# A change to a kernel

A Trainium2 kernel in raw Bass. Each change is traced through the code before it is run; then its result is given, and at the end why.

## The inputs

From the reference program:

~~~python
D_MODEL = 1024
BATCH = 1
SEQ = 128
DEPTH = 2
DEC_BATCH = 1
DEC_SEQ = 256
PAST_LEN = 128
GRID_W = 64
N_EVEN = (DEPTH + 1) // 2
N_ODD = DEPTH // 2
ROPE_THETA = 10000.0
Q_BLOCK = 128
EPS = 1e-6
DN_ALPHA = (2 * DEPTH) ** 0.25
DN_BETA = (8 * DEPTH) ** -0.25
H_A = 4
D_A = 64
H_B = 8
B_NOPE = 64
B_ROPE = 32
B_V = 64
B_QRANK = 256
B_KVRANK = 128
H_C = 8
G_C = 2
D_C = 64
H_D = 8
D_D = 64
NA_ROWS = 8
NA_COLS = 16
PEER_HEADS = 8
PEER_KEYS = 128
PEER_EXPERTS = PEER_KEYS * PEER_KEYS
PEER_DKEY = 256
PEER_TOPK = 16
PEER_CHUNK = 128
EVEN_SIZES = (H_A * 2 * D_A, H_A * 2 * D_A, H_A * 2 * D_A, B_QRANK, B_KVRANK, B_ROPE)
ODD_SIZES = (H_C * D_C, G_C * D_C, G_C * D_C, H_D * D_D, H_D * D_D, H_D * D_D)
EVEN_IN = 3 * H_A * 2 * D_A + B_QRANK + B_KVRANK + B_ROPE
ODD_IN = H_C * D_C + 2 * G_C * D_C + 3 * H_D * D_D
EVEN_MIX = H_A * 2 * D_A + H_B * B_V
ODD_MIX = H_C * D_C + H_D * D_D
kernel_name = 'hybrid_diffusion_prefix_step'
~~~

The reference program's inputs, by name, type and shape:

~~~text
x_prompt: float32 [1, 128, 1024]
x_sample: float32 [1, 256, 1024]
cache_a_k: float32 [1, 1, 128, 4, 2, 64]
cache_a_v: float32 [1, 1, 128, 4, 128]
cache_b_ckv: float32 [1, 1, 128, 128]
cache_b_kr: float32 [1, 1, 128, 32]
cache_c_k: float32 [1, 1, 128, 2, 64]
cache_c_v: float32 [1, 1, 128, 2, 64]
cache_d_k: float32 [1, 1, 128, 8, 64]
cache_d_v: float32 [1, 1, 128, 8, 64]
c: float32 [1, 1024]
c_ctx: float32 [1024]
w_mod: float32 [2, 1024, 6144]
b_mod: float32 [2, 6144]
ln1_g: float32 [2, 1024]
ln1_b: float32 [2, 1024]
ln2_g: float32 [2, 1024]
ln2_b: float32 [2, 1024]
ev_w_in: float32 [1, 1024, 1952]
ev_lam_q1: float32 [1, 64]
ev_lam_k1: float32 [1, 64]
ev_lam_q2: float32 [1, 64]
ev_lam_k2: float32 [1, 64]
ev_g_sub: float32 [1, 128]
ev_g_cq: float32 [1, 256]
ev_w_uq: float32 [1, 256, 768]
ev_g_ckv: float32 [1, 128]
ev_w_ukv: float32 [1, 128, 1024]
ev_w_out: float32 [1, 1024, 1024]
od_w_in: float32 [1, 1024, 2304]
od_g_qn: float32 [1, 64]
od_g_kn: float32 [1, 64]
od_rpb: float32 [1, 8, 15, 31]
od_w_out: float32 [1, 1024, 1024]
pk_w_q: float32 [2, 1024, 2048]
pk_k1: float32 [2, 128, 128]
pk_k2: float32 [2, 128, 128]
pk_u: float32 [2, 16384, 1024]
pk_v: float32 [2, 16384, 1024]
~~~

## The kernel

This version passes the check below. Parts that the changes do not touch are left out, as marked.

~~~python
from contextlib import ExitStack
import concourse.bass as bass
from concourse import mybir
F32 = mybir.dt.float32
U32 = mybir.dt.uint32
F32R = mybir.dt.float32r
F16 = mybir.dt.float16
ALU = mybir.AluOpType
ACT = mybir.ActivationFunctionType
AX = mybir.AxisListType
P = 128
D = 1024
KC = D // P
NT = 3
TOK = NT * P
# ... lines 16 to 20 left out
RING = 4
HEADS = 8
TOPK = 16
KEYS = 128
STOK = TOK - P
QUARTER = 32
PIECE = 8
PIECES = STOK // PIECE
SPILL = 64
# ... lines 30 to 35 left out
GLS = 4
# ... lines 37 to 41 left out
MODS = LAYERS * 6 * KC
# ... lines 43 to 56 left out
A_KT = A_QT + 8 * TOK
A_P = A_KT + 8 * 512
A_PT = A_P + 2 * TOK
A_TMP = A_PT + 2 * TOK
A_TAB = A_TMP + 2048
A_MROW = A_TAB + T_N
A_N = A_MROW + 2 * 512
A_BIAS, A_SC = A_QR, A_QR + 4096
SLAB = 44096
Q_G = SLAB - KEYS * STOK
S_HI = 29760
Q_S = Q_G
Q_V = Q_S + NT * 16 * 128
Q_I = Q_V + NT * 16 * 16
Q_IF = Q_I + NT * 16 * 16
Q_TV = Q_IF + NT * 16 * 16
Q_TP = Q_TV + NT * 128
Q_AB = Q_TP + NT * 128
Q_ABF = Q_AB + 2 * NT * 128
Q_EQ = Q_ABF + 2 * NT * 128
Q_ID = Q_EQ + 2048
Q_QS = Q_ID + 3 * NT * 128
Q_W32 = Q_QS
Q_KEYS = Q_QS + 2 * TOK
assert Q_KEYS + 2 * KEYS <= A_TAB and A_N <= S_HI
OA_N = KEYS * PIECE // 2
Q_HFS = 0
Q_HP = Q_HFS + KC * STOK
Q_GL = Q_HP + D
Q_SEL = Q_GL + GLS * STOK
Q_ROWS = Q_SEL + 5 * P
Q_HFP = Q_ROWS
Q_OA = Q_ROWS
Q_OB = Q_OA + 4 * OA_N
Q_IOT = Q_OB + 2 * OA_N
Q_IOE = Q_IOT + OA_N
Q_IT = Q_IOE + KEYS // 2
Q_SW = Q_IT + 2 * STOK
Q_RING = Q_G - ROWS * D
assert Q_SW + STOK <= Q_RING + FULL * D and Q_ROWS <= Q_RING
# ... lines 97 to 102 stand in the diff
    **dict.fromkeys(("gt_ps", "gt_evicted"), [4, 4, 4, 4]),
    **dict.fromkeys(("h_act", "h_dve", "xhi_act", "xlo_dve", "xlo_pool"), [3, 3, 3, 3]),
    **dict.fromkeys(("var", "std", "factors", "centred"), [3, 3, 3, 3]),
    **dict.fromkeys(("qk_ps",), [8, 16, 5, 8]),
    **dict.fromkeys(("qkT_dve",), [4, 8, 3, 4]),
    **dict.fromkeys(("qkT_act",), [4, 8, 2, 4]),
    **dict.fromkeys(("sc_ps", "p_ready", "pT_ready", "pT_ps", "o_ps", "o_ready", "mx"), [24, 24, 24, 24]),
# ... lines 110 to 115 stand in the diff
    **dict.fromkeys(("s_ps", "qs_ready"), [16, 16]),
    **dict.fromkeys(("s_ready",), [12, 12]),
    **dict.fromkeys(("pr_evicted",), [12, 15]),
    **dict.fromkeys(("o_turned", "oT_hi", "oT_ready"), [6, 6]),
    **dict.fromkeys(("it_ready", "pick_ps"), [3, 3]),
    **dict.fromkeys(("picked",), [1, 1]),
    **dict.fromkeys(("tv_ready", "tv_exp"), [2, 2]),
}
def since(name, n):
    return sum(SIGNALS[name][:n])
def build(nc, a):
    ctx = ExitStack()
    with ctx:
        sems = {}
        def sem(name):
            if name not in sems:
                sems[name] = ctx.enter_context(nc.semaphore(name))
            return sems[name]
        def sb(name, n):
            return ctx.enter_context(nc.sbuf_tensor(name, [P, n], F32))
        ring = sb("ring", RING * 1024)
        slab_at = nc.sbuf_base
        arena = sb("arena", SLAB)
        X = sb("x", 3 * D)
        def sbr(name, n):
            return ctx.enter_context(nc.sbuf_tensor(name, [P, n], F32R))
        def in_slab(name, first, n):
            return nc.alloc_sbuf_tensor_at(name, [P, n], F32R, offset=slab_at + 4 * first)
        ring_hi, ring_lo = (in_slab(name, S_HI + RING * 1024 * i, RING * 1024) for i, name in
# ... lines 145 to 150 stand in the diff
        bmod = sb("bmod", MODS)
        cT = sb("cT", 16)
        lncol = sb("lncol", 64)
        cs = sb("cs", KC * 32)
        pick = sb("pick", 2)
        stat = sb("stat", 3 * 12)
        mv = sb("mv", 6)
        rstd = sb("rstd", 3)
        nmean = sb("nmean", 3)
        nm = sb("nm", 24)
        nms = sb("nms", 24)
        rs = sb("rs", 24)
        rr = sb("rr", 24)
        lam = sb("lam", 6)
        ss = sb("ss", 32)
        ss2 = sb("ss2", 32)
        ps = ctx.enter_context(nc.psum_tensor("ps", [P, 8, 512], F32))
        def ar(off, n):
            return arena[:, off:off + n]
        uq_w, ukv_w, ckvT = ar(A_KT, 1536), ar(A_KT + 1536, 1024), ar(A_KT + 2560, 512)
        cqT = ar(A_P, 2 * TOK)
        ident = const[:, C_ID:C_ID + 128]
        iota = const[:, C_IOTA:C_IOTA + 128]
        ones = const[:, C_ONES:C_ONES + 128]
        Xv = X[:, :].rearrange("p (t d) -> p t d", t=NT)
# ... lines 176 to 181 stand in the diff
            return HFS[:, k:kn, P * t - P:P * t] if t else HFP[:, k:kn, :]
        xh = x_hi[:, :].rearrange("p (k t) -> p k t", k=KC)
        xl = x_lo[:, :].rearrange("p (k t) -> p k t", k=KC)
        modv = mod[:, :].rearrange("p (c l j k) -> p l j k c", c=2, l=LAYERS, j=6)
        def gate_room(n):
            return ar(Q_GT if n % 2 else A_GT, 2 * D).rearrange("p (c d) -> p c d", c=2)
        def norm_room(n):
            return ar(Q_LN if n % 2 else A_LN, 2 * D)
        def diag_room(n, c):
            return work_room(n) if c == 0 else ar(Q_DIAG if n % 2 else A_DIAG, D)
        def work_room(n):
            return ar(Q_WORK if n % 2 else A_WORK, D)
        def f32(x):
            return x.bitcast(F32)
        slot = [ring[:, n * 1024:(n + 1) * 1024] for n in range(RING)]
        slot_hi = [ring_hi[:, n * 1024:(n + 1) * 1024] for n in range(RING)]
        slot_lo = [ring_lo[:, n * 1024:(n + 1) * 1024] for n in range(RING)]
        GL = ar(Q_GL, GLS * STOK).rearrange("p (s t) -> p s t", s=GLS)
        SW = ar(Q_SW, STOK)
        HP = ar(Q_HP, D)
        HSEL, GATEP, WSEL = (ar(Q_SEL + P * i, P) for i in range(3))
        ROWU, ROWV = (ar(Q_SEL + P * i, P).bitcast(U32) for i in (3, 4))
        row = [ar(Q_RING + D * i, D) for i in range(ROWS)]
        OA = ar(Q_OA, 4 * OA_N).bitcast(F16).rearrange("p (b j e t) -> p b j e t", b=2, j=2, e=KEYS)
        OB = ar(Q_OB, 2 * OA_N).bitcast(F16).rearrange("p (b t e) -> p b t e", b=2, t=PIECE)
        IOE = ar(Q_IOE, KEYS // 2).bitcast(F16)
        G = ar(Q_G, KEYS * STOK).rearrange("p (e t) -> p e t", e=KEYS)
        PR = ar(A_PR, 3 * 2304).rearrange("p (t n) -> p t n", t=NT)
        QR = ar(A_QR, 3 * 768).rearrange("p (t n) -> p t n", t=NT)
        KR = ar(A_KR, 4 * 768).rearrange("p (b h n) -> p b h n", b=4, h=8)
        VR = ar(A_VR, 4 * 512).rearrange("p (b n) -> p b n", b=4)
        CA = ar(A_CA, 1024).rearrange("p (j n) -> p j n", j=2)
        CB = ar(A_CB, 256)
        QT = ar(A_QT, 8 * TOK).rearrange("p (j t) -> p j t", j=8)
        KT = ar(A_KT, 8 * 512).rearrange("p (j t) -> p j t", j=8)
        PB = ar(A_P, 2 * TOK).rearrange("p (j t) -> p j t", j=2)
        PT = ar(A_PT, 2 * TOK).rearrange("p (j t) -> p j t", j=2)
        TAB = ar(A_TAB, T_N)
        def out_rows(l, t, c, n):
            if c < 512:
# ... lines 222 to 225 left out
        IOT = ar(Q_IOT, OA_N).bitcast(F16).rearrange("p (e t) -> p e t", e=KEYS)
        IT16 = ar(Q_IT, 2 * STOK).bitcast(F16).rearrange("p (q t) -> p q t", q=4)
        MROW = ar(A_MROW, 1024).rearrange("p (i n) -> p i n", i=2)
        ktab = ar(Q_KEYS, 2 * KEYS)
        lq = lambda j: ar(A_TMP + 256 + 64 * j, 64)
        start, size, total = {}, {}, 0
        for l in range(LAYERS):
            for stage, chunks in ((("in", l), 4 * -(-IN_W[l] // 512)),
                                  *((m, 4 * MOD_STAGES[m][1]) for m in (("mod_b", "mod_c"), ("mod_d",))[l]),
                                  (("out", l), 8), (("q", l), 16), (("uv", l), 2 * KEYS)):
                start[stage], size[stage] = total, chunks
                total += chunks
        def turn_of(c):
            return c // RING + 1
        raw = set()
        for l in range(LAYERS):
            c0 = start["uv", l]
            raw.update(range(c0, c0 + 2 * KEYS))
# ... lines 244 to 251 left out
        def u_chunk(l, b):
            c0 = start["uv", l]
            return c0 + b if b < SPILL else c0 + 128 if b == SPILL else c0 + 129 + 2 * (b - SPILL - 1)
        def v_chunk(l, b):
            c0 = start["uv", l]
            return c0 + SPILL + (b + GLS) % SPILL if b < SPILL else c0 + 255 if b == KEYS - 1 else c0 + 130 + 2 * (b - SPILL)
# ... lines 258 to 261 left out
        MIDDLE = [(b - GLS) % SPILL for b in range(SPILL)]
# ... lines 263 to 267 left out
        def wait_loaded(engine, c):
            engine.wait_ge(loaded(c % RING), 16 * turn_of(c))
# ... lines 270 to 280 left out
        def used(pos):
            return sem(f"slot_used{pos}")
# ... lines 283 to 328 left out
        gl_dram = nc.dram_tensor("gelu_half", (SPILL, P, STOK), F32, kind="Internal").ap()
        block = ctx.enter_context(nc.Block())
        @block.sync
        def _(sp):
            def load(c, src):
# ... lines 334 to 336 left out
                elif c - RING in raw:
                    sp.wait_ge(used(pos), turn_of(c - RING))
                else:
                    sp.wait_ge(lo_done(pos), split_turn(c - RING))
                sp.dma_start(slot[pos], src).then_inc(loaded(pos), 16)
# ... lines 342 to 353 left out
            for l in range(LAYERS):
# ... lines 355 to 369 left out
                def fetch(b):
                    sp.wait_ge(sem(f"gl_stored{b % GLS}"), 16 * (SPILL // GLS - 1) * (l + 1))
                    sp.dma_start(GL[:, b % GLS, :], gl_dram[b]).then_inc(sem(f"gl_loaded{b % GLS}"), 16)
                src_of = {u_chunk(l, b): u[b] for b in range(KEYS)}
                src_of.update({v_chunk(l, b): v[b] for b in range(KEYS)})
# ... lines 375 to 377 left out
                for b in range(SPILL):
                    load(c0 + b + RING, src_of[c0 + b + RING])
                    if b < SPILL - GLS:
                        store(b)
                for i in range(SPILL):
                    load(c0 + SPILL + RING + i, src_of[c0 + SPILL + RING + i])
                    if i < SPILL - GLS:
                        fetch(MIDDLE[i + GLS])
# ... lines 386 to 388 left out
        def _(pool):
# ... lines 390 to 401 left out
            def low(c):
                pos = c % RING
                pool.wait_ge(hi_done(pos), split_turn(c))
                pool.tensor_tensor(slot_lo[pos], slot[pos], f32(slot_hi[pos]), ALU.subtract
# ... lines 406 to 412 left out
            def features(n):
                for t in range(NT):
                    pool.wait_ge(sem("xhi_act"), since("xhi_act", n) + t + 1)
                    r = slice(P * t, P * t + P)
                    pool.tensor_tensor(xl[:, XLO:, r], modulated(n, XLO, KC, t), f32(xh[:, XLO:, r]), ALU.subtract
# ... lines 418 to 423 left out
            def last_bias(t):
                pool.wait_ge(sem("scaled"), t + 1)
                pool.tensor_tensor(Xv[:, t, :], Xv[:, t, :], norm_room(3)[:, D:2 * D], ALU.add
                                   ).then_inc(sem("y_ready"), 1)
            def gather(l, r):
                at = row_slot[r]
                if at in row_slot[:r]:
                    last = max(i for i in range(r) if row_slot[i] == at)
# ... lines 432 to 434 left out
                pool.indirect_dma_start(row[at], None, table, bass.IndirectOffsetOnAxis(where[:, k:k + 1], axis=0)
                                        ).then_inc(sem(f"row_in{at}"), 16)
            def experts(l):
                c0 = start["uv", l]
                pool.wait_ge(sem("p_rows"), l + 1)
                for r in range(2 * P):
                    if r == EARLY_DOTS:
                        pool.wait_ge(sem("g_ps"), since("g_ps", l) + PIECES)
                    if r == 200:
                        pool.wait_ge(sem("w_ready"), since("w_ready", l) + QUARTER)
                        norm_rows(2 * l + 1)
                    gather(l, r)
                split(c0 + 2 * KEYS, c0 + 2 * KEYS + RING)
# ... lines 448 to 501 left out
        def _(pe):
            mm = pe.matmul
            pe.wait_ge(sem("silu_ready"), 1)
            def parts(out, x, y, first, last, check=False):
                mm(out, x[0], y[0], start=first, stop=False, skip_group_check=check)
                mm(out, x[0], y[1], start=False, stop=False, skip_group_check=check)
                return mm(out, x[1], y[0], start=False, stop=last, skip_group_check=check)
# ... lines 509 to 517 left out
            def mod_products(g, n, w):
                for j in range(4):
                    k = 4 * (n % 2) + j
                    r = slice(256 * (n // 2), 256 * (n // 2) + 256)
# ... lines 522 to 544 left out
            def mod_chunk(stage, n):
# ... lines 546 to 550 left out
                mod_products(g, q, slot[c % RING]).then_inc(used(c % RING), 1)
# ... lines 552 to 555 left out
            def project(stage, width, columns, between=None):
                groups = (width + 511) // 512
                def share(g, q, t):
                    n = in_width(stage[1], g) if stage[0] == "in" else 512
                    pos = (start[stage] + 4 * g + q) % RING
                    r = slice(P * t, P * t + P)
                    for k in range(2):
                        w = slice(512 * k, 512 * k + n)
                        ins = parts(ps[:, t + 3 * (g % 2), 0:n], (xh[:, 2 * q + k, r], xl[:, 2 * q + k, r]),
                                    (slot_hi[pos][:, w], slot_lo[pos][:, w]), q == 0 and k == 0, q == 3 and k == 1)
                    return ins
                for g in range(groups):
# ... lines 568 to 571 left out
                    if g == 0 and stage[0] == "in":
                        for tiles in ((0, 1), (2,)):
                            for q in range(4):
# ... lines 575 to 580 left out
                                if t == NT - 1:
                                    ins.then_inc(used((c + q) % RING), 1)
                    elif g < groups - 1:
                        for q in range(4):
# ... lines 585 to 591 left out
                            ins.then_inc(used((c + q) % RING), 1)
                    else:
                        for t in range(NT):
                            bank_free(t)
                            for q in range(4):
# ... lines 597 to 599 left out
                                if t == NT - 1:
                                    ins.then_inc(used((c + q) % RING), 1)
# ... lines 602 to 608 left out
            def columns_of(c, out, first=0):
                pos = c % RING
                pe.wait_ge(lo_done(pos), split_turn(c))
                for k in range(KC):
                    r = slice(P * k, P * k + P)
                    ins = parts(out, (slot_hi[pos][:, r], slot_lo[pos][:, r]), (xh[:, k, first:], xl[:, k, first:]),
                                k == 0, k == KC - 1)
                ins.then_inc(used(pos), 1)
# ... lines 617 to 704 left out
                    ins.then_inc(sem("hp_ps"), 1)
            def retrieve(l):
                pe.wait_ge(sem("keys_in"), 16 * (l + 1))
                for c in range(17):
                    if c < 16:
                        if c >= 2:
                            pe.wait_ge(sem("qs_ready"), since("qs_ready", l) + c - 1)
                        columns_of(start["q", l] + c, ps[:, 6 + c % 2, 0:TOK])
                    if c >= 1:
                        m = c - 1
                        pe.wait_ge(sem("qs_ready"), since("qs_ready", l) + m + 1)
                        if m == 4:
                            pe.wait_ge(sem("hp_ready"), since("hp_ready", l) + 2)
                        if m % 4 == 0 and m >= 8:
                            pe.wait_ge(sem("s_ready"), since("s_ready", l) + NT * (m // 4 - 1))
                        for t in range(NT):
                            ins = mm(ps[:, t + 3 * (m // 4 % 2), P * (m % 4):P * (m % 4) + P],
                                     ar(Q_QS, 2 * TOK)[:, TOK * (m % 2) + P * t:TOK * (m % 2) + P * t + P],
                                     ktab[:, KEYS * (m % 2):KEYS * (m % 2) + KEYS], start=True, stop=True)
                        ins.then_inc(sem("s_ps"), 1)
            def picks(l):
                pe.wait_ge(sem("s_ready"), since("s_ready", l) + 12)
                pe.wait_ge(sem("picked"), since("picked", l) + 1)
                for q in range(3):
                    for t in range(1, NT):
                        ins = pe.transpose(ps[:, 3 + q, P * t - P:P * t],
                                           ar(Q_ID, 9 * 128)[:, 128 * (NT * q + t):128 * (NT * q + t) + 128], ident)
                    ins.then_inc(sem("pick_ps"), 1)
            def experts(l):
                at = {name: since(name, l) for name in ("gelu", "w_ready", "g_ready", "oh_ready")}
                def build(p):
                    pe.wait_ge(sem("oh_ready"), at["oh_ready"] + p + 1)
                    if p >= 2:
                        pe.wait_ge(sem("g_ready"), at["g_ready"] + p - 1)
                    for t in range(PIECE):
                        for j in range(2):
                            ins = mm(ps[:, 2 * (p % 2) + t // 4, P * (t % 4):P * (t % 4) + P], OA[:, p % 2, j, :, t],
                                     OB[:, p % 2, t, :], start=(j == 0), stop=(j == 1))
                    ins.then_inc(sem("g_ps"), 1)
                def hidden(b):
# ... lines 745 to 750 stand in the diff
                                 start=(k == 0), stop=(k == KC - 1))
                    ins.then_inc(used(c % RING), 1)
                def outer(b):
                    c = v_chunk(l, b)
                    wait_loaded(pe, c)
                    pe.wait_ge(sem("w_ready"), at["w_ready"] + (b + 1 if b >= SPILL else MIDDLE.index(b) + 1))
                    for t in range(1, NT):
                        for q in range(2):
                            ins = mm(ps[:, t + 3 * q, :], GL[:, b % GLS, P * t - P:P * t],
                                     slot[c % RING][:, 512 * q:512 * q + 512], start=(b == MIDDLE[0]), stop=(b == KEYS - 1),
                                     skip_group_check=True)
                    ins.then_inc(used(c % RING), 1)
                for b in range(PLAIN):
                    hidden(b)
                picks(l)
                for b in range(PLAIN, SPILL):
                    hidden(b)
                    for p in pieces_of(b):
                        build(p)
                pe.wait_ge(sem("it_ready"), since("it_ready", l) + 3)
                pe.wait_ge(sem("g_ready"), at["g_ready"] + PIECES)
                for b in MIDDLE:
                    outer(b)
                hidden(SPILL)
                for b in range(SPILL, KEYS):
                    if b + 1 < KEYS:
                        hidden(b + 1)
                    m = b - KEYS + 4
                    if m >= 0:
                        if m:
                            pe.wait_ge(sem("gt_evicted"), since("gt_evicted", 2 * l + 1) + m)
                        gate(2 * l + 1, m // 2, m % 2, 0)
                    outer(b)
            for l in range(LAYERS):
                n = 2 * l
                if l:
                    turn("h_turned", lambda t, c: Xv[:, t, c:c + P], lambda t: wait_centred(n - 1, t))
                project(("in", l), IN_W[l], lambda t: wait_h(n, t))
                if l == 0:
                    for m in range(4):
# ... lines 791 to 815 left out
                project(("out", l), D, lambda t: pe.wait_ge(sem("oT_ready"), since("oT_ready", l) + 2 * t + 2),
# ... lines 817 to 823 left out
        def _(act):
            fn = act.activation
            act.wait_ge(sem("cT_in"), 16)
            csv = cs[:, :].rearrange("p (k r) -> p k r", k=KC)[:, :, 0:2]
            ctv = cT[:, :].rearrange("p (k c) -> p k c", k=KC)
            act.wait_ge(sem("pad_set"), 1)
            fn(csv, ctv, ACT.Exp, scale=-1.0).then_inc(sem("silu_exp"), 1)
            def mod_rows(g):
                if g >= 2:
                    act.wait_ge(sem("mod_turned"), g - 1)
                fn(MROW[:, g % 2, :], ps[:, 6 + g % 2, :], ACT.Copy).then_inc(sem("mod_rows"), 1)
# ... lines 835 to 838 left out
            fn(lam[:, 2:4], lam[:, 0:2], ACT.Exp).then_inc(sem("lam_exp"), 1)
            def high(c):
                pos = c % RING
                wait_loaded(act, c)
                fn(slot_hi[pos], slot[pos], ACT.Copy).then_inc(hi_done(pos), 1)
            def done(c):
                act.wait_ge(used(c % RING), turn_of(c))
# ... lines 846 to 856 left out
            def feature_half(n, t):
                l, w = n // 2, n % 2
                act.wait_ge(sem("h_turned"), since("h_turned", n) + 2 * t + 2)
                for k in range(4, KC):
                    ins = fn(modulated(n, k, k + 1, t)[:, 0, :], ps[:, t + 3, P * k - 512:P * k - 512 + P], ACT.Identity,
# ... lines 862 to 864 left out
            def feature_high(n, t):
                act.wait_ge(sem("h_act"), since("h_act", n) + t + 1)
                act.wait_ge(sem("h_dve"), since("h_dve", n) + t + 1)
                fn(xh[:, :, P * t:P * t + P], modulated(n, 0, KC, t), ACT.Copy).then_inc(sem("xhi_act"), 1)
            def gate_row(n, m, bank):
                act.wait_ge(sem("gt_ps"), since("gt_ps", n) + m + 1)
                fn(gate_room(n)[:, m // 2, 512 * (m % 2):512 * (m % 2) + 512], ps[:, bank, :], ACT.Copy
                   ).then_inc(sem("gt_evicted"), 1)
            def attention(l, g, mods=None):
                d, nq, nk, _, scale = group(l, g)
                for n in range(1, nq + nk, 2):
                    act.wait_ge(sem("qk_ps"), since("qk_ps", 2 * l + g) + n + 1)
                    if n < nq:
                        fn(QT[0:d, n, :], ps[0:d, 6 + n % 2, 0:TOK], ACT.Copy).then_inc(sem("qkT_act"), 1)
# ... lines 879 to 881 left out
                    else:
                        fn(KT[0:d, n - nq, :], ps[0:d, 6 + n % 2, :], ACT.Copy).then_inc(sem("qkT_act"), 1)
                biased = l == 1 and g == 1
                for n in range(PAIRS + 1):
                    if n < PAIRS:
                        for i in (2 * n, 2 * n + 1):
# ... lines 888 to 891 left out
                                act.wait_ge(sem("pT_ps"), since("pT_ps", 2 * l + g) + i - 1)
                            in_sb = biased and t > 0
                            src = SC[:, i % 2, 0:kn] if in_sb else ps[:, i % 2, 0:kn]
                            fn(PB[:, i % 2, 0:kn], src, ACT.Exp, bias=nms[:, i:i + 1], scale=1.0 if in_sb else scale,
                               accum_out=rs[:, i:i + 1]).then_inc(sem("p_ready"), 1)
                    if n:
                        for m in (2 * n - 2, 2 * n - 1):
                            j, t = job(l, g, m)
                            kn = P if t == 0 else TOK
                            act.wait_ge(sem("pT_ps"), since("pT_ps", 2 * l + g) + m + 1)
                            if m >= 2:
                                act.wait_ge(sem("o_ps"), since("o_ps", 2 * l + g) + m - 1)
                            fn(PT[:, m % 2, 0:kn], ps[:, 2 + m % 2, 0:kn], ACT.Copy).then_inc(sem("pT_ready"), 1)
                            if mods:
                                mod_done(mods[0], mods[1] + m)
                    if (l, g) == (0, 1) and n == 5:
                        root(ss2[:, 0:12], ss[:, 0:12], 1 / 128, "sub_ss", "sub_root", NT)
            def root(dst, src, scale, wait, done, pieces=1):
                act.wait_ge(sem(wait), pieces)
                fn(dst, src, ACT.Sqrt, scale=scale, bias=epsc).then_inc(sem(done), 1)
            def queries(l):
                for q in range(2):
                    act.wait_ge(sem("hp_ps"), since("hp_ps", l) + q + 1)
                    fn(HP[:, 512 * q:512 * q + 512], ps[:, 4 + q, :], ACT.Copy).then_inc(sem("hp_ready"), 1)
                for c in range(17):
                    if c < 16:
                        g = start["q", l] + c
                        act.wait_ge(used(g % RING), turn_of(g))
                        if c >= 2:
                            act.wait_ge(sem("s_ps"), since("s_ps", l) + c - 1)
                        fn(ar(Q_QS, 2 * TOK)[:, TOK * (c % 2):TOK * (c % 2) + TOK], ps[:, 6 + c % 2, 0:TOK],
                           ACT.Copy).then_inc(sem("qs_ready"), 1)
                        done(g)
                    if c >= 1 and c % 4 == 0:
                        cg = c // 4 - 1
                        act.wait_ge(sem("s_ps"), since("s_ps", l) + 4 * cg + 4)
                        for t in range(NT):
                            o = Q_S + t * 2048 + 512 * cg
                            fn(ar(o, 512), ps[:, t + 3 * (cg % 2), :], ACT.Copy
                               ).then_inc(sem("s_ready"), 1)
# ... lines 932 to 939 stand in the diff
                        c = start["uv", l] + 2 * SPILL - GLS + b - SPILL if b < SPILL + GLS else v_chunk(l, b - GLS)
                        act.wait_ge(used(c % RING), turn_of(c))
                    fn(GL[:, b % GLS, :], ps[:, 6 + b % 2, 0:STOK], ACT.Gelu).then_inc(sem("gelu"), 1)
                def part(p):
                    act.wait_ge(sem("g_ps"), at["g_ps"] + p + 1)
                    for h in range(2):
                        col = PIECE * p + 4 * h
                        ins = fn(G[:, :, col:col + 4],
                                 ps[:, 2 * (p % 2) + h, :].rearrange("p (t e) -> p e t", t=4), ACT.Copy)
                    ins.then_inc(sem("g_ready"), 1)
                def exponents(i, first, n):
                    act.wait_ge(sem("tv_ready"), since("tv_ready", l) + i + 1)
                    fn(ar(Q_TV + first, n), ar(Q_TV + first, n), ACT.Exp).then_inc(sem("tv_exp"), 1)
                for b in range(SPILL):
                    gelu(b)
                    if b == 12:
                        exponents(0, 0, P)
                    if b == 29:
                        exponents(1, P, STOK)
                    if b == PLAIN - 1:
                        for q in range(3):
                            act.wait_ge(sem("pick_ps"), since("pick_ps", l) + q + 1)
                            fn(IT16[:, q, :] if q < 2 else SW, ps[:, 3 + q, 0:STOK], ACT.Copy,
                               scale=1.0 if q < 2 else G_SCALE).then_inc(sem("it_ready"), 1)
# ... lines 964 to 972 stand in the diff
                        act.wait_ge(sem("p_dots"), l + 1)
                        fn(WSEL, HSEL, ACT.Gelu).then_inc(sem("p_gelu"), 1)
                    m = b - KEYS + 4
                    if m >= 0:
                        gate_row(2 * l + 1, m, 0)
                for c in range(start["uv", l] + 2 * KEYS - RING, start["uv", l] + 2 * KEYS - 2):
                    done(c)
            epsc = lam[:, 5:6]
            def deviation(n, t):
                act.wait_ge(sem("var"), since("var", n) + t + 1)
                fn(rstd[:, t:t + 1], mv[:, 2 * t + 1:2 * t + 2], ACT.Sqrt, bias=epsc).then_inc(sem("std"), 1)
            def normalize(n, t):
                deviation(n, t)
                act.wait_ge(sem("factors"), since("factors", n) + t + 1)
                fn(Xv[:, t, :], Xv[:, t, :], ACT.Identity, scale=rstd[:, t:t + 1], bias=nmean[:, t:t + 1]
                   ).then_inc(sem("centred"), 1)
            high(0)
            wait_features(0)
            feature_half(0, 0)
            feature_half(0, 1)
            feature_high(0, 0)
            high(1)
            feature_high(0, 1)
            feature_half(0, 2)
            feature_high(0, 2)
            high(2)
            high(3)
            for l in range(LAYERS):
                n = 2 * l
                for g in range((IN_W[l] + 511) // 512):
                    w = in_width(l, g)
                    last = g == (IN_W[l] + 511) // 512 - 1
                    if not last:
                        for q in range(4):
                            done(start["in", l] + 4 * g + q)
                    if l == 0 and g == 1:
                        root(ss2[:, 0:3], ss[:, 0:3], 1 / 256, "cq_ss", "cq_root")
                        root(ss2[:, 3:6], ss[:, 3:6], 1 / 128, "ckv_ss", "ckv_root")
                    for t in range(NT):
                        if last and t < NT - 1:
                            act.wait_ge(sem("rows_ps"), since("rows_ps", n) + t + 1)
                        elif last:
                            c = start["in", l] + 4 * g + 3
                            act.wait_ge(used(c % RING), turn_of(c))
                        fn(PR[:, t, 512 * g:512 * g + w], ps[:, t + 3 * (g % 2), 0:w], ACT.Copy
# ... lines 1018 to 1023 left out
                if l == 0:
                    for m in range(4):
                        mod_done("mod_b", m)
                    for k in range(2):
                        act.wait_ge(sem("c_ps"), k + 1)
                        fn(cqT[:, TOK * k:TOK * k + TOK], ps[:, k, 0:TOK], ACT.Copy).then_inc(sem("cT_ready"), 1)
                    act.wait_ge(sem("c_ps"), 3)
                    fn(ckvT[:, :], ps[:, 2, :], ACT.Copy).then_inc(sem("cT_ready"), 1)
                    m = 0
                    for t in range(NT):
                        for q in range(2):
                            act.wait_ge(sem("up_ps"), m + 1)
                            w = 512 - 256 * q
                            fn(QR[:, t, 512 * q:512 * q + w], ps[:, 4 + m % 4, 0:w], ACT.Copy
                               ).then_inc(sem("up_ready"), 1)
                            m += 1
                    for b in range(4):
                        for q in range(2):
                            act.wait_ge(sem("up_ps"), m + 1)
                            kv = ps[:, 4 + m % 4, :].rearrange("p (h j n) -> p h j n", h=4, j=2)
                            fn(KR[:, b, 4 * q:4 * q + 4, 0:64], kv[:, :, 0, :], ACT.Copy)
                            fn(VR[:, b, 256 * q:256 * q + 256].rearrange("p (h n) -> p h n", h=4), kv[:, :, 1, :],
                               ACT.Copy).then_inc(sem("up_ready"), 1)
# ... lines 1047 to 1052 left out
                for b in range(6):
                    act.wait_ge(sem("o_turned"), since("o_turned", l) + b + 1)
                    t, q = b // 2, b % 2
                    fn(xh[:, 4 * q:4 * q + 4, P * t:P * t + P], ps[:, t + 3 * q, :].rearrange("p (k n) -> p k n", k=4),
                       ACT.Copy).then_inc(sem("oT_hi"), 1)
# ... lines 1058 to 1079 left out
                if l == 0:
                    done(start["uv", l] + 2 * KEYS - 2)
                    wait_features(n + 2)
                    feature_half(n + 2, 0)
                    done(start["uv", l] + 2 * KEYS - 1)
# ... lines 1085 to 1095 left out
        def _(dve):
# ... lines 1097 to 1105 left out
            csv = cs[:, :].rearrange("p (k r) -> p k r", k=KC)[:, :, 0:2]
            ctv = cT[:, :].rearrange("p (k c) -> p k c", k=KC)
# ... lines 1108 to 1114 left out
            for at in range(KC, MODS, 3 * KC):
                link(ts(bmod[:, at:at + KC], bmod[:, at:at + KC], 1.0, None, ALU.add))
# ... lines 1117 to 1129 left out
            link(tt(lam[:, 4:5], lam[:, 3:4], lam[:, 2:3], ALU.subtract))
            link(ts(lam[:, 4:5], lam[:, 4:5], -LAM_INIT, None, ALU.add))
            link(ts(rows[:, R_SUB:R_SUB + 128], rows[:, R_SUB:R_SUB + 128], 1.0 - LAM_INIT, None, ALU.mult))
            def combined(n):
                l, w = n // 2, n % 2
                g, b = (lncol[:, 16 * (n - 1) + 8 * i:16 * (n - 1) + 8 * i + 8].unsqueeze(2).to_broadcast([P, KC, 2])
                        for i in range(2))
                scale, shift = modv[:, l, 3 * w + 1], modv[:, l, 3 * w]
                tmp = ss2[:, 0:2 * KC].rearrange("p (k c) -> p k c", k=KC)
# ... lines 1139 to 1142 left out
            def features(n):
# ... lines 1144 to 1154 left out
                def low(t):
                    r = slice(P * t, P * t + P)
                    dve.wait_ge(sem("xhi_act"), since("xhi_act", n) + t + 1)
                    tt(xl[:, 0:XLO, r], modulated(n, 0, XLO, t), f32(xh[:, 0:XLO, r]), ALU.subtract
# ... lines 1159 to 1175 left out
            def diagonals(n):
                l, w = n // 2, n % 2
                for c in range(2):
                    tt(diag_room(n, c).rearrange("p (k n) -> p k n", k=KC),
                       ident.unsqueeze(1).to_broadcast([P, KC, P]),
                       modv[:, l, 3 * w + 2, :, c:c + 1].to_broadcast([P, KC, P]), ALU.mult
                       ).then_inc(sem("diag"), 1)
            def out_columns(l):
                for b in range(6):
                    dve.wait_ge(sem("oT_hi"), since("oT_hi", l) + b + 1)
                    t, q = b // 2, b % 2
                    r = slice(P * t, P * t + P)
                    tt(xl[:, 4 * q:4 * q + 4, r], ps[:, t + 3 * q, :].rearrange("p (k n) -> p k n", k=4),
                       f32(xh[:, 4 * q:4 * q + 4, r]), ALU.subtract).then_inc(sem("oT_ready"), 1)
            def norm(n):
# ... lines 1191 to 1194 left out
                def residual(t):
                    sampled = n % 2 == 0 or t > 0
                    if n % 2:
                        if t:
                            c = v_chunk(n // 2, KEYS - 1)
                            dve.wait_ge(used(c % RING), turn_of(c))
                    else:
                        c = start["out", n // 2]
                        if t == 0:
                            dve.wait_ge(used((c + 3) % RING), turn_of(c + 3))
                        if t < NT - 1:
                            dve.wait_ge(sem("rows_ps"), since("rows_ps", n + 1) + t + 1)
                        else:
                            dve.wait_ge(used((c + 7) % RING), turn_of(c + 7))
# ... lines 1209 to 1258 left out
            def prep0():
                dve.wait_ge(sem("pr_evicted"), since("pr_evicted", 0) + 3)
                dve.wait_ge(sem("table_in"), 16)
                for at, w, off, r, name in ((N_CQ, 256, 0, R_CQ, "cq"), (N_CKV, 128, 3, R_CKV, "ckv")):
                    x = PR[:, :, at:at + w]
# ... lines 1264 to 1267 left out
                for at, w, off, r, name in ((N_CQ, 256, 0, R_CQ, "cq"), (N_CKV, 128, 3, R_CKV, "ckv")):
                    x = PR[:, :, at:at + w]
# ... lines 1270 to 1326 left out
            def attention(l, g, mods=None):
# ... lines 1328 to 1343 left out
                for n in range(PAIRS + 2):
# ... lines 1345 to 1360 left out
                    if n >= 2:
                        r = slice(2 * n - 4, 2 * n - 2)
# ... lines 1363 to 1386 left out
            def retrieve(l):
# ... lines 1388 to 1390 left out
                dve.tensor_copy(IOT, iota.unsqueeze(2).to_broadcast([P, KEYS, PIECE]))
# ... lines 1392 to 1421 left out
                def winners(first, last):
# ... lines 1423 to 1429 left out
                    m = slice(HEADS * first, HEADS * last)
                    link(dve.tensor_copy(ss[:, m], Tf[:, m, 0]))
                    tt(Tf[:, m], Tf[:, m], ss[:, m].unsqueeze(2).to_broadcast([P, HEADS * (last - first), TOPK]),
                       ALU.subtract).then_inc(sem("tv_ready"), 1)
# ... lines 1434 to 1451 left out
                def gates(i, first, last, out):
                    dve.wait_ge(sem("tv_exp"), since("tv_exp", l) + i + 1)
                    m = slice(HEADS * first, HEADS * last)
                    link(dve.tensor_reduce(ss[:, m], Tf[:, m], AX.X, ALU.add))
                    link(dve.reciprocal(ss2[:, m], ss[:, m]))
                    return tt(out.rearrange("p (m n) -> p m n", n=TOPK), Tf[:, m],
                              ss2[:, m].unsqueeze(2).to_broadcast([P, HEADS * (last - first), TOPK]), ALU.mult)
                winners(0, 1)
                pairs(0, 1)
                first, second = ar(Q_ID, P), ar(Q_ID + NT * P, P)
                stt(ar(Q_EQ, P), first, float(KEYS), second, ALU.mult, ALU.add)
                link(stt(ar(Q_EQ + P, P), second, float(KEYS), first, ALU.mult, ALU.add))
                ts(ROWU, ar(Q_EQ, P), float(l * KEYS * KEYS), None, ALU.add)
                link(ts(ROWV, ar(Q_EQ + P, P), float(l * KEYS * KEYS), None, ALU.add))
                dve.tensor_copy(ss[:, 24:25], ss[:, 0:1]).then_inc(sem("p_rows"), 1)
                winners(1, NT)
                gates(0, 0, 1, GATEP)
                pairs(1, NT)
                gates(1, 1, NT, ar(Q_ID + 7 * P, STOK)).then_inc(sem("picked"), 1)
            def experts(l):
                at = {name: since(name, l) for name in ("gelu", "w_ready", "g_ps", "e1_ready", "row_used")}
                dve.wait_ge(sem("it_ready"), since("it_ready", l) + 3)
                link(dve.tensor_copy(IT16[:, 2, :], SW))
                link(tt(IT16[:, 3, :], SW, IT16[:, 2, :], ALU.subtract))
                def one_hots(p):
                    col = slice(PIECE * p, PIECE * p + PIECE)
                    def over(q):
                        return IT16[:, q, col].unsqueeze(1).to_broadcast([P, KEYS, PIECE])
                    if p >= 2:
                        dve.wait_ge(sem("g_ps"), at["g_ps"] + p - 1)
                    high, low = OA[:, p % 2, 0], OA[:, p % 2, 1]
                    tt(low, over(0), IOT[:, :, :], ALU.is_equal).then_inc(sem("e1_ready"), 1)
                    tt(OB[:, p % 2], IT16[:, 1, col].unsqueeze(2).to_broadcast([P, PIECE, KEYS]),
                       IOE.unsqueeze(1).to_broadcast([P, PIECE, KEYS]), ALU.is_equal)
                    dve.wait_ge(sem("e1_ready"), at["e1_ready"] + p + 1)
                    tt(high, low, over(2), ALU.mult)
                    tt(low, low, over(3), ALU.mult).then_inc(sem("oh_ready"), 1)
                def product(b):
                    if b < SPILL - GLS:
                        dve.wait_ge(sem(f"gl_loaded{b % GLS}"), 16 * ((SPILL // GLS - 1) * l + b // GLS + 1))
                    else:
# ... lines 1493 to 1498 stand in the diff
                    row_in(k)
                    dve.tensor_tensor_reduce(row[row_slot[k]], row[row_slot[k]], HP, 1.0, 0.0, ALU.mult, ALU.add,
                                             HSEL[:, k:k + 1]).then_inc(sem("row_used"), 1)
                def weigh():
                    dve.wait_ge(sem("p_gelu"), l + 1)
                    link(tt(WSEL, WSEL, GATEP, ALU.mult))
                def accumulate(k):
                    row_in(P + k)
                    x = row[row_slot[P + k]]
                    if k:
                        dve.wait_ge(sem("row_used"), at["row_used"] + P + k)
                        stt(HP, x, WSEL[:, k:k + 1], HP, ALU.mult, ALU.add).then_inc(sem("row_used"), 1)
                    else:
                        ts(HP, x, WSEL[:, 0:1], None, ALU.mult).then_inc(sem("row_used"), 1)
                dots, sums = 0, 0
                for p in range(PIECES):
                    one_hots(p)
                dve.wait_ge(sem("g_ready"), since("g_ready", l) + PIECES)
                product(MIDDLE[0])
                for i in range(SPILL):
                    if i + 1 < SPILL:
                        product(MIDDLE[i + 1])
# ... lines 1521 to 1528 stand in the diff
                        if dots < P:
                            dot(dots)
                            dots += 1
                            if dots == P:
                                dve.wait_ge(sem("row_used"), at["row_used"] + P)
                                dve.tensor_copy(ss[:, 25:26], HSEL[:, P - 1:P]).then_inc(sem("p_dots"), 1)
                    if b == SPILL + 18:
                        weigh()
                    while b >= SPILL + 18 and sums < P and 44 * sums < P * (b - SPILL - 17):
                        accumulate(sums)
                        sums += 1
                dve.wait_ge(sem("row_used"), at["row_used"] + 2 * P)
            for l in range(LAYERS):
                n = 2 * l
                features(n)
                if l:
                    affine(n - 1)
                (prep0 if l == 0 else prep1)()
                if l == 0:
                    mod_columns(4)
                attention(l, 0, ("mod_d", 0) if l else ("mod_b", 4))
                attention(l, 1, None if l else ("mod_c", 0))
                dve.wait_ge(sem("mod_ready"), 24 if l else 18)
                diagonals(n)
                for m in ((1, 2), (3,))[l]:
                    combined(m)
                out_columns(l)
                norm(n)
                features(n + 1)
                affine(n)
                retrieve(l)
                experts(l)
                norm(n + 1)
def kernel(**inputs):
    import numpy as np
    import concourse.bacc as _bacc
    from concourse import mybir as _mybir
    from concourse.bass_utils import run_bass_kernel_spmd as _run
    g = {k: np.asarray(v) for k, v in inputs.items()}
    f = np.float32
# ... lines 1569 to 1587 left out
    for rot, c_cos, c_sin in ((64, T_COSA, T_SINA), (32, T_COSB, T_SINB)):
# ... lines 1589 to 1592 left out
        for t in range(2):
            r = slice(128 * t, 128 * t + 128)
# ... lines 1595 to 1633 left out
    for k, v in arrays.items():
        v = np.ascontiguousarray(v)
        assert v.dtype == np.float32, k
# ... lines 1637 to 1649 left out
~~~

## The check

Each version is built for the chip and then run in the instruction-level simulator with its race detector on. The run must end, and the outputs must be finite and agree with the reference within bounds. A version can fail by a data race, a semaphore race, a deadlock, NaN or inf, wrong values, a read of memory that it has not written, or a refusal by the build. The simulator fills memory that was never written with NaN and refuses most reads of bytes that still belong to an earlier tile.

## Change 1, to the kernel above

~~~diff
--- before.py
+++ after.py
@@ -97,6 +97,10 @@
 A_MOD = A_KT - 16 * 1024
 A_GT, A_LN, A_DIAG, A_WORK = A_QT, A_KT, A_P, A_QT + 2 * D
 Q_LN, Q_GT, Q_DIAG, Q_WORK = Q_G, Q_G + 2 * D, Q_G + 4 * D, Q_G + 5 * D
+Q_XS = Q_WORK + D
+Q_US = Q_XS + 2 * KC * STOK
+USLOTS = 3
+assert Q_US + USLOTS * 2 * D <= Q_G + SPILL * STOK
 SIGNALS = {
     **dict.fromkeys(("h_turned",), [6, 6, 6, 6]),
     **dict.fromkeys(("diag",), [2, 2, 2, 2]),
@@ -110,6 +114,7 @@
     **dict.fromkeys(("rows_ps",), [2, 2, 2, 2]),
     **dict.fromkeys(("g_ps", "g_ready", "oh_ready", "e1_ready"), [PIECES, PIECES]),
     **dict.fromkeys(("gelu", "w_ready"), [128, 128]),
+    **dict.fromkeys(("us_hi", "us_spent"), [KEYS - SPILL, KEYS - SPILL]),
     **dict.fromkeys(("row_used",), [256, 256]),
     **dict.fromkeys(("hp_ps", "hp_ready"), [2, 2]),
     **dict.fromkeys(("p_rows", "p_dots", "p_gelu"), [1, 1]),
@@ -145,6 +150,7 @@
                             enumerate(("ring_hi", "ring_lo")))
         x_hi, x_lo = (in_slab(name, S_HI + 2 * RING * 1024 + KC * TOK * i, KC * TOK) for i, name in
                       enumerate(("x_hi", "x_lo")))
+        xs, us = in_slab("xs_split", Q_XS, 2 * KC * STOK), in_slab("u_split", Q_US, USLOTS * 2 * D)
         const = sb("const", C_N)
         rows = sb("rows", R_N)
         mod = sb("mod", MODS * 2)
@@ -176,6 +182,10 @@
         HF = ar(0, KC * TOK).rearrange("p (k t) -> p k t", k=KC)
         HFS = ar(Q_HFS, KC * STOK).rearrange("p (k t) -> p k t", k=KC)
         HFP = ar(Q_HFP, KC * P).rearrange("p (k t) -> p k t", k=KC)
+        xs_hi, xs_lo = (xs[:, KC * STOK * i:KC * STOK * i + KC * STOK].rearrange("p (k t) -> p k t", k=KC) for i in range(2))
+        def u_half(b, i):
+            at = 2 * D * ((b - SPILL) % USLOTS) + D * i
+            return us[:, at:at + D]
         def modulated(n, k, kn, t):
             if n % 2 == 0:
                 return HF[:, k:kn, P * t:P * t + P]
@@ -745,6 +755,16 @@
                     if b >= 2:
                         pe.wait_ge(sem("gelu"), at["gelu"] + b - 1)
                     c = u_chunk(l, b)
+                    if b >= SPILL:
+                        if b == SPILL:
+                            pe.wait_ge(sem("xs_lo"), l + 1)
+                        pe.wait_ge(used(c % RING), turn_of(c))
+                        for k in range(KC):
+                            r = slice(P * k, P * k + P)
+                            ins = parts(ps[:, 6 + b % 2, 0:STOK], (u_half(b, 0)[:, r], u_half(b, 1)[:, r]),
+                                        (xs_hi[:, k, :], xs_lo[:, k, :]), k == 0, k == KC - 1)
+                        ins.then_inc(sem("us_spent"), 1)
+                        return
                     wait_loaded(pe, c)
                     for k in range(KC):
                         ins = mm(ps[:, 6 + b % 2, 0:STOK], slot[c % RING][:, P * k:P * k + P], HFS[:, k, :],
@@ -932,8 +952,11 @@
             def experts(l):
                 at = {name: since(name, l) for name in ("g_ps",)}
                 def gelu(b):
-                    c = u_chunk(l, b)
-                    act.wait_ge(used(c % RING), turn_of(c))
+                    if b < SPILL:
+                        c = u_chunk(l, b)
+                        act.wait_ge(used(c % RING), turn_of(c))
+                    else:
+                        act.wait_ge(sem("us_spent"), since("us_spent", l) + b - SPILL + 1)
                     if GLS <= b < SPILL:
                         act.wait_ge(sem(f"gl_stored{b % GLS}"), 16 * ((SPILL // GLS - 1) * l + b // GLS))
                     if b >= SPILL:
@@ -964,9 +987,24 @@
                     if b >= PLAIN:
                         for p in pieces_of(b):
                             part(p)
+                def products_done(e):
+                    act.wait_ge(sem("w_ready"), since("w_ready", l) + MIDDLE.index(e) + 1)
+                def high_u(b):
+                    if b < SPILL + USLOTS:
+                        products_done(min((Q_US - Q_G + 2 * D * (b - SPILL + 1) - 1) // STOK, MIDDLE[-1]))
+                    else:
+                        act.wait_ge(sem("us_spent"), since("us_spent", l) + b - SPILL - USLOTS + 1)
+                    wait_loaded(act, u_chunk(l, b))
+                    fn(u_half(b, 0), slot[u_chunk(l, b) % RING], ACT.Copy).then_inc(sem("us_hi"), 1)
+                products_done((Q_US - Q_G - 1) // STOK)
+                fn(xs_hi, HFS, ACT.Copy).then_inc(sem("xs_hi"), 1)
+                high_u(SPILL)
+                high_u(SPILL + 1)
                 for b in range(SPILL, KEYS):
                     if b == SPILL:
                         gelu(b)
+                    if b + 2 < KEYS:
+                        high_u(b + 2)
                     if b + 1 < KEYS:
                         gelu(b + 1)
                     if b == SPILL + 16:
@@ -1493,6 +1531,13 @@
                         dve.wait_ge(sem("gelu"), at["gelu"] + b + 1)
                     w = GL[:, b % GLS, :]
                     stt(w, w, 1.0 / G_SCALE, G[:, b, :], ALU.mult, ALU.mult).then_inc(sem("w_ready"), 1)
+                def low_x():
+                    dve.wait_ge(sem("xs_hi"), l + 1)
+                    tt(xs_lo, HFS, f32(xs_hi), ALU.subtract).then_inc(sem("xs_lo"), 1)
+                def low_u(b):
+                    c = u_chunk(l, b)
+                    dve.wait_ge(sem("us_hi"), since("us_hi", l) + b - SPILL + 1)
+                    tt(u_half(b, 1), slot[c % RING], f32(u_half(b, 0)), ALU.subtract).then_inc(used(c % RING), 1)
                 def row_in(r):
                     dve.wait_ge(sem(f"row_in{row_slot[r]}"), 16 * row_turn(l, r))
                 def dot(k):
@@ -1521,8 +1566,15 @@
                     while dots < EARLY_DOTS + MIDDLE_DOTS * (i + 1) // SPILL:
                         dot(dots)
                         dots += 1
+                    if i == SPILL - 10:
+                        low_x()
+                    if i == SPILL - 2:
+                        low_u(SPILL)
+                low_u(SPILL + 1)
                 for b in range(SPILL, KEYS):
                     product(b)
+                    if b + 2 < KEYS:
+                        low_u(b + 2)
                     if b == SPILL + QUARTER:
                         diagonals(2 * l + 1)
                     for _ in range(3):
~~~

### Trace

1. Hunks in order.
 - Constants `Q_XS`, `Q_US`, `USLOTS = 3`, with an assert.
 - `SIGNALS`: `us_hi`, `us_spent`, 64 per layer.
 - Two F32R aliases in the slab, `xs` and `us`.
 - Views `xs_hi`, `xs_lo`, `u_half`.
 - PE `hidden(b)` for b >= 64: three-product split matmuls into bank 6+b%2. It waits on `xs_lo` and `used`, and increments `us_spent` instead of `used`.
 - ACT `gelu`: waits on `us_spent` for b >= 64.
 - ACT: `products_done`, `high_u`, the `xs_hi` copy.
 - DVE: `low_x` and `low_u`; the latter increments `used`.
 - DVE: placement of those calls.

2. Layout in floats. `Q_G` = 44096-32768 = 11328. `Q_WORK`+D = 17472 = `Q_XS`; 4096 more gives `Q_US` = 21568; 6144 more gives 27712. `Q_G + SPILL*STOK` = 27712, so the assert holds with equality. G column b occupies 256 floats, so `xs` covers columns 24..39 and `us` covers 40..63 (8 per slot). The norm, gate and diagonal rooms end at 17472, column 24, and do not overlap. `ring_hi` starts at 29760. No SBUF is added.

3. Are G columns 24..63 dead when overwritten? `MIDDLE` is 60,61,62,63,0,...,59. `products_done((Q_US-Q_G-1)//STOK)` = `products_done(39)`, index 43, waits for `w_ready` base+44, so columns 60..63 and 0..39 are consumed; `xs_hi` then writes 24..31. `low_x` writes 32..39 after `xs_hi`. `high_u(64)` ends at float 12287 of G, column 47, count 52. `high_u(65)`: column 55, count 60. `high_u(66)`: column 63, clamped by `min` to 59, index 63, count 64. Columns 60..63 come first in `MIDDLE`, so the clamp covers them. All three slots close. `low_u` waits for `us_hi` and inherits this.

4. Slot reuse. `high_u(67)` takes slot 0 and waits for `us_spent` 67-64-3+1 = 1, meaning `hidden(64)` is complete. A middle trip, b=100: count 34, `hidden(97)`. Last, b=127: count 61, `hidden(124)`. `us_hi` increments: 64, 65, then b+2 for b=64..125, total 64, matching `SIGNALS`; `us_spent` also gives 64. Layer 1's bases are right.

5. Who writes PE's operands? `xs_lo` >= l+1 implies `xs_hi`, since `low_x` waits for it. `used(c)` >= turn comes from `low_u(b)`, which waited for `us_hi`, in turn after `wait_loaded(act, ...)`. Both halves and both xs parts precede the matmul. The passing code relies on the same transitivity: Pool's `low` reads `slot` after only `hi_done`.

6. Raw slot release. ACT reads `slot`, then DVE reads it and increments `used`; SP reloads once `used` reaches the turn. Both reads precede the release. PE no longer reads the raw slot for these chunks, so its removed `wait_loaded` is not missed.

7. Can `used` be met by a wrong increment, now that PE and DVE both raise it? Chunks from c0+128: u64, u65, v64, u66, v65, u67, ... Position 0 goes v56 (PE), u64 (DVE), v65 (PE). Each chunk is loaded only after the previous occupant's increment, so increments are serial. Could `low_u(67)` raise position 1 past PE's wait for u65? It follows `product(65)`, which waits for `gelu(65)`, which waits for `us_spent` 2, raised by PE after that wait. Ordered. `low_u(66)` and `low_u(68)` on position 3: `product(66)` orders them likewise.

8. `gelu(64)` also waits for `used` of chunk 124, while `low_u(64)` may already have raised the same semaphore for chunk 128. ACT first waits for `us_spent` 1, and `hidden(64)` waited for chunk 128's increment, so that increment is ordered before ACT's second wait. For b >= 68, `v_chunk(b-4)` shares its position with v(b-2), whose outer precedes `hidden(b)` on PE; `us_spent` orders it too.

9. Deadlock on entry? `high_u(64)` needs chunk 128 loaded, so chunk 124 used, so `outer(56)`, index 60, `w_ready` 61. DVE has issued all 64 middle products before `low_u(64)` at i=62, since trip i issues `product(MIDDLE[i+1])`. `low_x` at i=54 needs `xs_hi`, which needs only 44 products of the 56 issued. `low_u(65)` needs chunk 129, so `outer(57)`, count 62. These are available.

10. Steady state. At b=64, ACT runs `gelu(64)` (PE `hidden(64)`), `high_u(66)` (chunk 131, needs `outer(59)`), `gelu(65)`. DVE runs `product(64)`, `low_u(66)`. PE runs `hidden(65)`, `outer(64)`. At b=65, `high_u(67)` needs chunk 133: `used` of 129, given by `low_u(65)`; SP's earlier load of 132 needs `low_u(64)`. In general u(b+2)'s load needs u(b) released, and the preceding load v(b) needs `outer(b-2)`, whose `product(b-2)` is two trips back. At b=125, `high_u(127)` and `low_u(127)` close the series. No cycle appears.

11. PSUM. `hidden(b)` still waits for `gelu` b-1 before writing bank 6+b%2; ACT reads only after `us_spent`, attached to the last matmul, which the Trainium skill's PSUM page gives as a completion signal. The `k == 0` start flag sits only on the first of 24 matmuls and `stop` on the last; no other group shares the bank. Since matmuls land in issue order, the sum is well formed.

12. Operand legality and values. Stationary `[128,128]` F32R and moving `[128,256]` F32R match the form of `columns_of`. The hi copy and the subtract to lo match `high` and `features`. Only lo*lo is dropped, so accuracy stays near fp32. The views are `[P,8,256]` on both sides. HFS stays unchanged: the old `hidden(127)` read it until the end.

13. End of phase. Chunk 253's `used` now means `low_u(127)`, not `hidden(127)`. Does a writer need the latter? ACT has passed `gelu(127)`, hence `us_spent` 64; DVE passed `product(127)` behind it. Pool's split waits for `hi_done` from ACT. SP's reload of slot 253 touches only the raw ring. One place stays unseen: the layer-1 table load into `A_TAB` (at or above 26304, so possibly inside us slot 2), which is in left-out lines. That range could reach G columns above 64, so its old guard must already lie late, but nothing printed fixes it.

14. Four semaphores are added; the printed names do not suggest nearness to the 256 on the core, of which some are reserved.

15. Weighing: no fault is found in the printed lines. The riskiest new access is `high_u(66)` and `low_u(66)` over columns 56..63, closed by `products_done(min(..., MIDDLE[-1]))`; next is the shared `used`, closed by step 7's chain. The remaining doubt is the unseen table load. The forecast is a pass.

Verdict before the run: it passes the check (chance of passing: 80 in 100).

### Result

The version passed the check. It also gave the right result on a Trainium2 chip.

## Why change 1 passed

A near version failed with a data race:

~~~text
RaceCondition: Single-core race (core 0)
WRITE(u_split_54) without proper synchronization with prior op READ(arena) which is DVE instruction #1112, but this WRITE is only synchronized with DVE instructions through #1107.
[cut]
~~~

From that version to this one:

~~~diff
--- before.py
+++ after.py
@@ -185,5 +185,5 @@
         xs_hi, xs_lo = (xs[:, KC * STOK * i:KC * STOK * i + KC * STOK].rearrange("p (k t) -> p k t", k=KC) for i in range(2))
         def u_half(b, i):
-            at = 2 * D * (b % USLOTS) + D * i
+            at = 2 * D * ((b - SPILL) % USLOTS) + D * i
             return us[:, at:at + D]
         def modulated(n, k, kn, t):
~~~

The easiest place to break is the entry into the split weights: `u_split` lies over `G` columns 40 to 63, which DVE's `product` calls are still reading. `high_u(b)` guards its first three writes with `products_done(min((Q_US - Q_G + 2 * D * (b - SPILL + 1) - 1) // STOK, MIDDLE[-1]))`. That gives column 47 (count 52), 55 (count 60) and the clamped 59 (count 64).

These bounds hold only if b=64 writes slot 0, b=65 slot 1 and b=66 slot 2. The line `at = 2 * D * ((b - SPILL) % USLOTS) + D * i` makes it so.

The near version used `b % USLOTS`. Since 64 % 3 is 1, `high_u(64)`, which fills only the first half of a slot, wrote columns 48 to 51 after a `products_done` wait that covers only up to 47, though its load wait, through `outer(56)`, covered them. `high_u(65)` wrote 56 to 59 after a `products_done` wait up to 55; its load wait, through `outer(57)`, covered 56 and 57, so 58 and 59 were open. The second halves are written by `low_u` on DVE, after its wait for `us_hi`, which carries ACT's wait for `w_ready`. The message fits: a WRITE of `u_split_54` against a DVE READ of `arena` at #1112, synchronized only through #1107. The pair is likely `high_u(65)` and the `product` of column 58 or 59; the message does not name the columns. Reuse three chunks later was sound under either mapping. The rule, that the wait must cover the bytes written, comes from the code's arithmetic, with the message as confirmation.

The trace in hindsight. The forecast was right. Step 3 decided it: counts 44, 52, 60 and 64 recount correctly, as do the layout in step 2 and the reuse counts 1, 34 and 61 in step 4. One slip runs through step 3: `high_u(64)` does not end at float 12287, column 47, nor `high_u(65)` at column 55, nor `high_u(66)` at column 63. Those are the ends of their slots; `high_u` writes only the first D floats, for b=64 columns 40 to 43, and `low_u` writes 44 to 47, so the printed waits for b=64 and b=65 are wider than the ACT writes need. Step 3 took the b-to-slot mapping for granted and did not quote the `(b - SPILL) % USLOTS` line, which is where the near version fails. Step 13 rested partly on left-out lines for the table load, and step 14 guessed at the semaphore total. The pass settles both for the checker, and the correct chip run agrees. The shared `used` counts of steps 7 and 8 raised no semaphore race.

To carry over. When a rotating buffer is laid over a region still being consumed and its first waits are computed from addresses, evaluate slot index and wait bound together for the first pass round the slots; a modulo on an index whose starting value is not a multiple of the slot count shifts the writes away from their guards.
